# A change to a kernel

A Trainium2 kernel in raw Bass. Each change is traced through the code before it is run; then its result is given, and at the end why.

## The inputs

From the reference program:

~~~python
D_MODEL = 1024
BATCH = 1
SEQ = 1024
DEPTH = 1
D_MIX = D_MODEL
S5_WIDTH = D_MIX // 2
S5_GROUP = 16
S5_GROUPS = S5_WIDTH // S5_GROUP
S5_STATE = 64
ML_WIDTH = D_MIX - S5_WIDTH
ML_HEADS = 4
ML_HEAD_DIM = ML_WIDTH // ML_HEADS
ML_CHUNK = 64
CONV_WIDTH = 4
D_IN = S5_WIDTH + 4 * ML_WIDTH + 2 * ML_HEADS
N_EXPERTS = 32
TOP_K = 4
D_FF = D_MODEL
SWIGLU_LIMIT = 7.0
SWIGLU_ALPHA = 1.702
MOE_BLOCK = 128
RMS_EPS = 1e-5
LN_EPS = 1e-6
kernel_name = "hymba_s5_mlstm_moe_block"
~~~

The reference program's inputs, by name, type and shape:

~~~text
x: float32 [1, 1024, 1024]
norm_mix_g: float32 [1, 1024]
w_in: float32 [1, 1024, 2568]
s5_log_dt: float32 [1, 32]
s5_a_re: float32 [1, 32, 64]
s5_a_im: float32 [1, 32, 64]
s5_b_re: float32 [1, 32, 64, 16]
s5_b_im: float32 [1, 32, 64, 16]
s5_c_re: float32 [1, 32, 16, 64]
s5_c_im: float32 [1, 32, 16, 64]
s5_d: float32 [1, 512]
s5_w_glu: float32 [1, 512, 512]
s5_b_glu: float32 [1, 512]
ml_conv_w: float32 [1, 4, 1024]
ml_conv_b: float32 [1, 1024]
ml_b_gates: float32 [1, 8]
ml_norm_g: float32 [1, 512]
w_out: float32 [1, 1024, 1024]
norm_ffn_g: float32 [1, 1024]
w_router: float32 [1, 1024, 32]
b_router: float32 [1, 32]
w_up: float32 [1, 32, 1024, 2048]
b_up: float32 [1, 32, 2048]
w_down: float32 [1, 32, 1024, 1024]
b_down: float32 [1, 32, 1024]
norm_final_g: float32 [1024]
~~~

## The kernel

This version passes the check below. Parts that the changes do not touch are left out, as marked.

~~~python
from contextlib import ExitStack
import math
import concourse.bass as bass
from concourse import mybir
F32 = mybir.dt.float32
F32R = mybir.dt.float32r
BF16 = mybir.dt.bfloat16
U32 = mybir.dt.uint32
I32 = mybir.dt.int32
ALU = mybir.AluOpType
ACT = mybir.ActivationFunctionType
AX = mybir.AxisListType
P = 128
T = 1024
D = 1024
# ... lines 16 to 19 left out
F = 1024
# ... lines 21 to 33 left out
COLS = WAVES * BLOCKS
# ... lines 35 to 45 left out
NC = T // CH
# ... lines 47 to 52 left out
QUAD = 4
# ... lines 54 to 64 left out
    def sb(name, shape, dt):
        return ctx.enter_context(nc.sbuf_tensor(prefix + name, shape, dt))
# ... lines 67 to 69 left out
    def sem(name):
        sems.append(nc.alloc_semaphore(prefix + name))
        return sems[-1]
# ... lines 73 to 79 left out
    sb, ps, sem = allocators(nc, ctx, "keep_")
    return {
        "h3_out": sem("h3_out"),
        "ident": sb("ident", [P, P], F32),
# ... lines 84 to 90 left out
        "plan": sb("plan", [1, E], I32),
# ... lines 92 to 100 left out
    def sb(name, shape, dt):
        return ctx.enter_context(nc.sbuf_tensor("mix_" + name, shape, dt))
# ... lines 103 to 112 left out
def project(nc, p, u_dram, tabs, lags, rhos, gates_dram, mix, keep):
    with ExitStack() as ctx:
        sb, ps, sem = allocators(nc, ctx, "pr_")
# ... lines 116 to 123 left out
        ident = keep["ident"]
# ... lines 125 to 247 left out
        with nc.Block() as block:
# ... lines 249 to 258 left out
            def _(sp):
                for j in range(TT):
# ... lines 261 to 263 left out
                    if j == 0:
                        sp.dma_start(gain[:, :], p["norm_mix_g"][0:1, :].to_broadcast([P, D])).then_inc(gain_in, 16)
# ... lines 266 to 271 left out
                sp.dma_start(s["dt"][:, :], p["s5_log_dt"][0:1, :].to_broadcast([P, GROUPS])).then_inc(params_in, 16)
# ... lines 273 to 277 left out
                for n in range(PRAW, len(pieces)):
# ... lines 279 to 284 left out
                    if n == PRAW + 1:
# ... lines 286 to 291 left out
                        sp.dma_start(K7, p["s5_d"][0:1, :].rearrange("a (g q) -> a g q", q=GP).to_broadcast([P, GROUPS, GP])).then_inc(d_in, 16)
# ... lines 293 to 303 left out
            def _(pool):
# ... lines 305 to 309 left out
                pool.memset(ident[:, :], 0.0).then_inc(consts_set, 1)
# ... lines 311 to 359 left out
            def _(act):
# ... lines 361 to 378 left out
                def read(m):
                    n, what, i, part = units[m]
                    act.wait_ge(unit_ready, m + 1)
                    bank = acc[m % 4]
                    if what == "qk":
                        at = CONV - 1 + part * 512
                        nc.scalar.copy(mix["qk"][:, i, at:at + 512], bank[:, :]).then_inc(unit_read, 1)
# ... lines 386 to 392 left out
                    elif what == "u":
# ... lines 394 to 396 left out
                        nc.scalar.copy(out, bank[:, :].rearrange("p (c t) -> p c t", t=SUB)).then_inc(unit_read, 1)
                    elif what == "v":
# ... lines 399 to 401 left out
                        nc.scalar.copy(mix["v"][:, 2 * part:2 * part + 2, 2 * i:2 * i + 2, 0:HD],
                                       bank[:, :].rearrange("p (j h e) -> p j h e", j=2, h=2)).then_inc(unit_read, 1)
# ... lines 404 to 410 left out
                def w_out_of(q):
# ... lines 412 to 414 left out
                    bank = ps_t[q % 2][:, :].rearrange("p (g n) -> p g n", g=QUAD)
                    nc.scalar.copy(W3[q % 2][:, :, GN:], bank)
                    nc.scalar.copy(W3[q % 2][:, :, 0:GN], bank[:, :, GN:]).then_inc(w3_done, 1)
# ... lines 418 to 430 left out
                for m in range(FIRST, len(units)):
# ... lines 432 to 449 left out
                    if m == LOG_AT:
# ... lines 451 to 453 left out
                        nc.scalar.activation(f_abs, f_abs, ACT.Exp, scale=-1.0).then_inc(exp_set, 1)
                        act.wait_ge(exp_set, 1)
                        nc.scalar.activation(f_abs, f_abs, ACT.Ln, bias=1.0).then_inc(log_set, 1)
# ... lines 457 to 464 left out
                    if m == COLS_AT:
# ... lines 466 to 468 left out
                        nc.scalar.activation(cols[:, 2, :], ps_c[:, 7 * HC:8 * HC], ACT.Exp, scale=-1.0).then_inc(cols_set, 1)
            @block.tensor
            def _(pe):
                def turn(j):
# ... lines 473 to 525 left out
                for m, (n, what, i, part) in enumerate(units):
# ... lines 527 to 556 left out
                    if m == ENDS_AT:
                        pe.wait_ge(loc_set, 1)
                        pe.transpose(ps_c[0:1, 0:HC], m_rows[:, CH - 1:CH], ident[0:HC, 0:HC])
                        pe.transpose(ps_c[0:1, HC:2 * HC], log_sum[:, CH - 1:CH], ident[0:HC, 0:HC]).then_inc(ends_turned, 1)
                    if m == CARRY_AT:
# ... lines 562 to 564 left out
                        pe.transpose(ps_c[0:HC, 4 * HC:4 * HC + 1], carried[:, 0, :], ident[0:1, 0:1]).then_inc(carried_spread, 1)
# ... lines 566 to 572 left out
            def _(v):
# ... lines 574 to 578 left out
                def mean(j):
                    v.wait_ge(squared, j + 1)
                    v.tensor_scalar(meansq[:, j:j + 1], sumsq[:, j:j + 1], 1.0 / D, RMS_EPS, ALU.mult, ALU.add).then_inc(mean_set, 1)
# ... lines 582 to 655 left out
                def powers():
# ... lines 657 to 685 left out
                    while n < SUB:
                        def spread(tile):
# ... lines 688 to 737 left out
                def fine_and_coarse_turns():
# ... lines 739 to 754 left out
                    while n < NCH // FINE:
                        def spread(tile):
# ... lines 757 to 821 left out
                def over_chunks():
                    v.wait_ge(ends_copied, 1)
                    for h in range(HEADS):
                        own = slice(h * NC, h * NC + NC - 1)
# ... lines 826 to 843 left out
    sb, ps, sem = allocators(nc, ctx, "st_")
# ... lines 845 to 854 left out
        "bank": [ps(f"bank{i}", [P, 512], F32) for i in range(4)],
# ... lines 856 to 859 left out
    for i, at in ((0, GN), (1, 0)):
# ... lines 861 to 864 left out
def mlstm(nc, p, u_dram, tabs, lags, rhos, mix, st, keep):
    with ExitStack() as ctx:
        sb, ps, sem = allocators(nc, ctx, "mlstm_")
        out = sb("out", [P, NC, HEADS, HD + 1], F32)
        ident, m_rows = keep["ident"], mix["m_rows"]
# ... lines 870 to 890 left out
        scale, shift = rstd, denom
        ps_m, ps_s, ps_k = st["bank"][0:3]
        ps_c = [st["bank"][3], ps("ps_c", [P, 512], F32)]
# ... lines 894 to 913 left out
        BATCHES = [slice(0, 2), slice(2, 4), slice(4, 6), slice(6, 7), slice(7, 8)]
# ... lines 915 to 918 left out
        with nc.Block() as block:
# ... lines 920 to 957 left out
            def _(act):
                def weights(c):
# ... lines 960 to 968 left out
                    for h in range(HEADS):
                        ins = nc.scalar.activation(w_inter[:, h, :], by_head(ps_m)[:, h, :], ACT.Exp, scale=-1.0,
                                                   bias=m_before[:, h, c:c + 1])
# ... lines 972 to 978 left out
                def norm(c):
# ... lines 980 to 982 left out
                    for h in range(HEADS):
                        ins = nc.scalar.activation(normed[:, c % 2, h, :], out[:, c, h, 0:HD], ACT.Identity,
                                                   scale=scale[:, c, h:h + 1], bias=shift[:, c, h:h + 1])
# ... lines 986 to 1070 left out
            def _(v):
# ... lines 1072 to 1111 left out
                def key_state(c):
# ... lines 1113 to 1115 left out
                    v.tensor_tensor(k_state[:, c % 2, :, :], by_head(ps_k),
                                    w_state[:, :, c].unsqueeze(2).to_broadcast([P, HEADS, HD]), ALU.mult).then_inc(k_done, 1)
# ... lines 1118 to 1170 left out
    half, k = n // KD, ORDER[n % KD]
    return p["w_out"][0].rearrange("(k p) n -> p k n", p=P)[:, k, half * 512:(half + 1) * 512]
def s5(nc, p, g_dram, tabs, mix, st, keep):
    with ExitStack() as ctx:
        sb, ps, sem = allocators(nc, ctx, "s5_")
# ... lines 1176 to 1203 left out
        def part(q, at):
# ... lines 1205 to 1207 left out
        with nc.Block() as block:
# ... lines 1209 to 1285 left out
            def _(act):
# ... lines 1287 to 1306 left out
                for m, (i, half) in enumerate(units):
# ... lines 1308 to 1310 left out
                    nc.scalar.activation(gate[:, m % 2, :], acc[m % 6][:, :], ACT.Sigmoid, bias=b[:, i:i + 1]).then_inc(gate_done, 1)
# ... lines 1312 to 1348 left out
def project_out_route(nc, p, h3_dram, t_dram, table, mix, keep):
    with ExitStack() as ctx:
        sb, ps, sem = allocators(nc, ctx, "por_")
        HALF = 512
# ... lines 1353 to 1362 left out
        ident = keep["ident"]
# ... lines 1364 to 1413 left out
        two, three, threes, plan_a, plan_b, plan_c, over, over_1 = (
            split_q[0:1, 2 * D - (i + 1) * E:2 * D - i * E] for i in range(8))
# ... lines 1416 to 1418 left out
        bank = [ps(f"bank{j}", [P, HALF], F32) for j in range(TT)]
# ... lines 1420 to 1457 left out
        with nc.Block() as block:
# ... lines 1459 to 1497 left out
            def _(pool):
# ... lines 1499 to 1523 left out
                pool.dma_start(gain, p["norm_ffn_g"][0:1, :].to_broadcast([P, D])).then_inc(gain_in, 16)
# ... lines 1525 to 1541 left out
            def _(act):
                def square_of(j, half, done):
                    nc.scalar.activation(square, h2(j)[:, half * HALF:(half + 1) * HALF], ACT.Square,
                                         scale=1.0 / math.sqrt(D), accum_out=sums[:, half, j:j + 1]).then_inc(done, 1)
# ... lines 1546 to 1594 left out
            def _(pe):
# ... lines 1596 to 1603 left out
                def turn(j):
# ... lines 1605 to 1650 left out
                def bias(j):
# ... lines 1652 to 1705 left out
            def _(v):
# ... lines 1707 to 1715 left out
                def add_left(j):
                    v.wait_ge(x_in[j * X_PARTS // TT], 16)
                    v.wait_ge(used, KD) if j == TT - 1 else v.wait_ge(left_ready, j + 1)
                    v.tensor_tensor(h2(j)[:, 0:HALF], h2(j)[:, 0:HALF], bank[j][:, :], ALU.add).then_inc(left_added, 1)
                def add_right(j):
                    v.wait_ge(ready, j + 1)
                    v.tensor_tensor(h2(j)[:, HALF:], h2(j)[:, HALF:], bank[j % ROT][:, :], ALU.add).then_inc(acc_read, 1)
# ... lines 1723 to 1752 left out
                def place(j):
                    link(v.tensor_scalar(at_expert[:, j, :], top_idxf[:, j, :], float(COLS), None, ALU.mult))
                    v.wait_ge(rank_ready, j + 1)
                    v.tensor_tensor(weighted, onehot4[:, j, :, :],
                                    psR[:, j * E:(j + 1) * E].unsqueeze(1).to_broadcast([P, K4, E]), ALU.mult).then_inc(rank_read, 1)
# ... lines 1758 to 1774 left out
                def add_bias(j):
                    for half in range(2):
# ... lines 1777 to 1779 left out
                        v.tensor_tensor(h2(j)[:, cols], h2(j)[:, cols], bank[u % ROT][:, :], ALU.add).then_inc(acc_read, 1)
# ... lines 1781 to 1785 left out
                def plan_with_bias():
# ... lines 1787 to 1792 left out
                    step(v.tensor_tensor(overs[:, :, :], cnt_f[:, :].unsqueeze(1).to_broadcast([1, 3, E]), over_at[:, :, :], ALU.is_gt))
                    step(v.tensor_tensor(act_f[:, :, :], cnt_f[:, :].unsqueeze(1).to_broadcast([1, WAVES - 1, E]),
# ... lines 1795 to 1815 left out
                    step(v.tensor_tensor(keep["order"][:, :], ord_2[:, :],
                                         threes[:, E - 1:E].to_broadcast([1, (WAVES - 1) * E]), ALU.add))
                    add_bias(6)
                    steps_done()
                    step(v.scalar_tensor_tensor(keep["plan"][:, :], over[:, :], -3.0, plan_c[:, :], ALU.mult, ALU.add))
# ... lines 1821 to 1860 left out
def weights(p, e, j):
    w_up, w_down = p["w_up"][0], p["w_down"][0]
    if j < 8:
        w, half, rows = w_up, (j // 2) % 2 * F + (j // 4) * 512, (j % 2) * 4
    else:
        w, half, rows = w_down, (j % 2) * 512, (j // 2 - 4) * 4
    src = w[bass.ds(e, 1), rows * P:(rows + 4) * P, half:half + 512]
    return src.rearrange("a (k p) n -> p (a k) n", p=P)
def experts(nc, p, t_dram, h3_dram, keep, out):
    with ExitStack() as ctx:
        sb, ps, sem = allocators(nc, ctx, "ex_")
        done_rows = sb("done_rows", [P, 3, D], F32)
# ... lines 1873 to 1875 left out
        hidden = lin
        h_hi = sb("h_hi", [P, PAIR, 8, P], F32R)
# ... lines 1878 to 1883 stand in the diff
        x_hi = sb("x_hi", [P, PAIR, KD, P], F32R)
        x_lo = sb("x_lo", [P, PAIR, KD, P], F32R)
        one = sb("one", [P, 1], F32)
        one_above = sb("one_above", [P, 1], F32)
        places, ident, nowhere, x_rows = keep["places"], keep["ident"], keep["nowhere"], keep["x_rows"]
        end_rows = sb("end_rows", [P, 2, D], F32)
# ... lines 1890 to 1919 left out
        g_first_seeded, g_seeded, l_seeded = sem("g_first_seeded"), sem("g_seeded"), sem("l_seeded")
# ... lines 1921 to 1923 left out
        y_a_read = sem("y_a_read")
        y_b_read = sem("y_b_read")
# ... lines 1926 to 1932 stand in the diff
        squared = sem("squared")
        eps_added = sem("eps_added")
# ... lines 1935 to 1947 left out
        final_gain = end_rows[:, 0, :]
# ... lines 1949 to 1953 left out
        BATCHES = [slice(0, 4), slice(4, 6), slice(6, 8)]
        def final_tile(j):
            if j < 3:
                return done_rows[:, j, :]
            if j == 3:
# ... lines 1959 to 1964 stand in the diff
        def turns(kind, blocks):
            return 4 * blocks - (2 if kind is LAST else 0)
        def x_turn_no(kind, b):
            return 2 * (b if kind is ALONE else b - 1)
        def h_turn_no(kind, half, blocks):
            return 2 * (blocks if kind is ALONE else blocks - 1) + half * blocks
# ... lines 1971 to 1986 left out
        def passes(eng, e, body):
            plan = eng.value_load(keep["plan"][0:1, bass.ds(e, 1)], min_val=1, max_val=8 * 2 * E + 7)
            n = eng.snap(plan >> 3)
            with eng.If((plan & 1) > 0):
                body(n, e, 2, plan)
            with eng.If((plan & 4) > 0):
                body(n, e, 2, plan, AHEAD, True)
            with eng.If((plan & 2) > 0):
                body(n + paired(plan), e, 1, plan)
        def passes_of_pe(eng, e, body):
            plan = eng.value_load(keep["plan"][0:1, bass.ds(e, 1)], min_val=1, max_val=8 * 2 * E + 7)
            n = eng.snap(plan >> 3)
            with eng.If((plan & 5) > 0):
                body(n, e, 2, plan, AHEAD, eng.snap(plan & 1))
            with eng.If((plan & 2) > 0):
# ... lines 2002 to 2006 left out
        def single_follows(e, plan):
            return 1 if e is LAST_E else (plan & 2) >> 1
        def last_passes(eng, body):
            e = LAST_E
            plan = eng.value_load(keep["plan"][0:1, e:e + 1], min_val=1, max_val=8 * 2 * E + 7)
            n = eng.snap(plan >> 3)
            with eng.If((plan & 1) > 0):
                with eng.If((plan & 2) > 0):
                    body(n, e, 2, plan, AHEAD)
                with eng.Else():
                    body(n, e, 2, plan, LAST)
            with eng.If((plan & 2) > 0):
                body(n + (plan & 1), e, 1, plan, LAST)
        def more_items(eng, body, end=None, most=None):
            if most is None:
                most = eng.value_load(keep["most"][0:1, 0:1], min_val=0, max_val=T)
            with eng.If(most > SLOTS):
                for w in range(1, WAVES):
                    with eng.Fori(0, E) as e:
                        at = (w - 1) * E
                        more = eng.value_load(keep["more"][0:1, bass.ds(e + at, 1)], min_val=0, max_val=1)
                        with eng.If(more > 0):
                            n = eng.value_load(keep["order"][0:1, bass.ds(e + at, 1)], min_val=E,
# ... lines 2030 to 2032 left out
                if end is not None:
                    end()
        with nc.Block() as block:
            @block.sync
            def _(sp):
# ... lines 2038 to 2040 left out
                def final_load(j):
                    sp.dma_start(final_tile(j), h3_t[:, j, :]).then_inc(final_in[j], 16)
                def final_store(j, before):
# ... lines 2044 to 2049 stand in the diff
                        if j == 4:
                            sp.wait_ge(lo_done, n * CHUNKS + (LOW + RAW_USED))
                        final_load(j)
                    for j in range(TT):
                        final_store(j, 0)
                    sp.wait_ge(stored, 16 * TT)
                    sp.wait_ge(rows_out, 16 * blocks)
                    sp.sem_inc(rows_written, 1)
                def norm_again():
                    sp.wait_ge(all_added, 1)
                    for j in range(TT):
                        final_load(j)
                    for j in range(TT):
                        final_store(j, TT)
                    sp.wait_ge(stored, 2 * 16 * TT)
                def one_pass(n, e, blocks, plan, kind=None, small=False):
                    if e is LAST_E:
                        for j in range(EARLY):
                            load(n, e, j)
                    else:
                        n = sp.snap(n)
                        with sp.If(n > 0):
                            for j in range(EARLY):
                                load(n, e, j)
                    for j in range(EARLY, CHUNKS):
# ... lines 2075 to 2083 stand in the diff
                    for j in range(CHUNKS):
                        load(n, e, j)
                more_items(sp, later, norm_again)
            @block.gpsimd
# ... lines 2088 to 2093 stand in the diff
                    pool.tensor_tensor(passed[:, :], ident[:, 0:1], ident[:, 0:1], ALU.add).then_inc(passed_done, 1)
                def gather(n, at, second, turn):
                    pool.tensor_copy(gather_at[:, 0:1], places[:, bass.ds(at, 1), 0:1].rearrange("p b o -> p (b o)"))
                    pool.tensor_copy(gather_at[:, 1:2], places[:, bass.ds(second, 1), 0:1].rearrange("p b o -> p (b o)")).then_inc(gather_set, 1)
                    pool.wait_ge(gather_set, n + 1)
                    pass_on(turn)
                    for b in range(PAIR):
                        pool.indirect_dma_start(
# ... lines 2102 to 2110 stand in the diff
                    pool.wait_ge(scatter_set, n + 1)
                    pool.wait_ge(y_a_read, n + 2)
                    pool.wait_ge(y_b_read, n + 2)
                    pass_on(turn + 1)
                    for b in range(PAIR):
                        to = scatter_at[:, b, 0:1] if b < blocks else nowhere[:, 0:1]
                        pool.indirect_dma_start(
                            out=h3_dram, out_offset=bass.IndirectOffsetOnAxis(ap=to, axis=0),
                            in_=y[:, b, :], in_offset=None, bounds_check=last_token, oob_is_err=False,
                            compute_op=ALU.add).then_inc(y_free[b], 16)
                def carry_on(turn):
                    if turn > 1:
                        pool.wait_ge(carried, turn - 1)
                    pool.tensor_tensor(carry[:, :], ident[:, 0:1], ident[:, 0:1], ALU.add).then_inc(carried, 1)
                def power(i, again):
                    part = BATCHES[i]
                    pool.wait_ge(squared, again * TT + part.stop)
                    pool.tensor_scalar(mean[:, part], mean[:, part], RMS_EPS, None, ALU.add).then_inc(eps_added, 1)
                    pool.wait_ge(eps_added, 2 + i + again * len(BATCHES))
                    pool.tensor_tensor(rstd[:, part], mean[:, part], neg_half[:, 0:part.stop - part.start], ALU.pow).then_inc(rstd_set, 1)
                def add_rows(b, blocks):
                    to = scatter_at[:, b, 0:1] if b < blocks else nowhere[:, 0:1]
                    pool.indirect_dma_start(
                        out=h3_dram, out_offset=bass.IndirectOffsetOnAxis(ap=to, axis=0),
# ... lines 2135 to 2140 stand in the diff
                    pool.tensor_copy(scatter_at[:, 0:1, :], places[:, bass.ds(at, 1), :])
                    pool.tensor_copy(scatter_at[:, 1:2, :], places[:, bass.ds(second, 1), :]).then_inc(scatter_set, 1)
# ... lines 2143 to 2146 left out
                    pass_on(turn + 1)
                    for b in range(blocks):
                        pool.indirect_dma_start(
# ... lines 2150 to 2157 stand in the diff
                    pool.wait_ge(y_b_read, n + 2)
                    carry_on(1)
                    for j in range(TT):
# ... lines 2161 to 2172 stand in the diff
                        pool.indirect_dma_start(
                            out=out_rows, out_offset=bass.IndirectOffsetOnAxis(ap=scatter_at[:, b, 0:1], axis=0),
                            in_=x_rows[:, b, :], in_offset=None, bounds_check=last_token, oob_is_err=False).then_inc(rows_out, 16)
                def one_pass(n, e, blocks, plan, kind=AHEAD, small=False):
                    n = pool.snap(n)
                    follows = single_follows(e, plan) if blocks == 2 and kind is AHEAD else 0
                    own = pool.snap(e * COLS + (paired(plan) if blocks == 1 else 0))
                    second = pool.snap(own + three_blocks(plan) + 1)
                    after = pool.snap(e * COLS + COLS - follows * (COLS - 1))
                    if kind is AHEAD:
# ... lines 2183 to 2203 stand in the diff
                pool.memset(one_above[SMALL:P, :], 0.0).then_inc(ones_set, 1)
                pool.wait_ge(ones_set, 3)
# ... lines 2206 to 2214 left out
                last = pool.snap((plan >> 3) + ((plan >> 1) & (plan & 1)))
                last_passes(pool, one_pass)
# ... lines 2217 to 2229 stand in the diff
                def norm_again():
                    carry_on(2)
# ... lines 2232 to 2239 left out
            def _(act):
# ... lines 2241 to 2255 left out
                def h_high(n, kind, half, blocks, small):
                    for b in range(blocks):
# ... lines 2258 to 2260 left out
                        nc.scalar.activation(h_hi[:, b, 4 * half:4 * half + 4, 0:rows],
                                             ps_t[i % 2][:, :].rearrange("p (k t) -> p k t", k=4)[:, :, 0:rows],
                                             ACT.Copy, scale=1.0 / ALPHA).then_inc(
                                           t_hi, count_of(kind, blocks, i))
                def silu(n, half, blocks, small):
# ... lines 2266 to 2268 left out
                    for b in range(blocks):
                        if small and b:
                            act.wait_ge(glu_done, n * 10 + (4 * half + 2))
# ... lines 2272 to 2292 stand in the diff
                    nc.scalar.copy(under[0:SMALL, j % 4 // 2 if j < 8 else j % 2, :], bank[SMALL:P, :]).then_inc(glu_done, 1)
                def y_out(n, j, read, blocks, small):
# ... lines 2295 to 2297 left out
                    for b in range(blocks):
# ... lines 2299 to 2301 left out
                        ins = nc.scalar.activation(y[:, b, col:col + 512], y_bank(j, b, blocks)[:, :], ACT.Copy,
                                                   scale=scatter_at[:, b, 1:2].bitcast(F32))
                    ins.then_inc(read, 1)
                def square(j, again):
# ... lines 2306 to 2308 left out
                    nc.scalar.activation(junk, final_tile(j), ACT.Square, scale=D ** -0.5,
                                         accum_out=mean[:, j:j + 1]).then_inc(squared, 1)
                def square_row(b):
                    act.wait_ge(row_added, b + 1)
                    act.wait_ge(squared, TT)
                    if b:
# ... lines 2315 to 2324 stand in the diff
                    if kind is not ALONE:
                        hi(n, SPLIT - 1, True)
                    act.wait_ge(lin_read, n * 4)
                    act.wait_ge(y_b_read, n + 1)
                    if blocks == 2:
                        seed_l(ps_l[0], 0)
                        seed_l(ps_l[1], 0, small).then_inc(l_seeded, 1)
                    else:
                        seed_l(ps_l[0], 0).then_inc(l_seeded, 1)
# ... lines 2334 to 2341 stand in the diff
                            seed_g(ps_g[0], 1)
                            seed_g(ps_g[1], 1, small).then_inc(g_seeded, 1)
                        if blocks == 2 and j == 4:
# ... lines 2345 to 2352 stand in the diff
                            under_out(n, j, l_bank(j // 4, 1, blocks))
                        if small and j in (10, 11):
# ... lines 2355 to 2357 left out
                        if kind is AHEAD and j == 10:
# ... lines 2359 to 2366 left out
                        if j + SPLIT < CHUNKS or (kind is AHEAD and j < CHUNKS - 1):
                            hi_ahead(n, j + SPLIT)
                        if j == 9 and kind is AHEAD:
                            x_high(n, kind, blocks, 0, next_turn_no(blocks))
                        if kind is LAST and j in (6, 7, 8):
                            for t in range(4 if j == 8 else 2):
                                square(2 * j - 12 + t, 0)
# ... lines 2374 to 2380 stand in the diff
                hi(0, 1, False)
                for half in range(2):
# ... lines 2383 to 2385 left out
                act.wait_ge(primed, 1)
                act.wait_ge(ones_set, 3)
# ... lines 2388 to 2409 stand in the diff
                more_items(act, later, norm_again)
            @block.vector
            def _(v):
# ... lines 2413 to 2443 left out
                def fold(n, to, i, turn):
                    v.wait_ge(glu_done, n * 10 + turn)
# ... lines 2446 to 2467 left out
                def scale(j, again):
                    v.wait_ge(rstd_set, again * len(BATCHES) + 1 + [j < batch.stop for batch in BATCHES].index(True))
                    v.wait_ge(final_in[j], 32 if again else 16)
                    v.scalar_tensor_tensor(final_tile(j), final_tile(j), rstd[:, j:j + 1], final_gain,
                                           ALU.mult, ALU.mult).then_inc(result_set, 1)
                def norm_all_but_last(n, blocks):
                    v.wait_ge(final_gain_in, 16)
                    for j in range(TT):
                        scale(j, 0)
# ... lines 2477 to 2482 left out
                    for b in range(blocks):
                        v.scalar_tensor_tensor(x_rows[:, b, :], x_rows[:, b, :], row_rstd[:, b:b + 1], final_gain,
                                               ALU.mult, ALU.mult).then_inc(row_done, 1)
                def item(n, kind, blocks, small=False):
                    if kind is not ALONE:
                        for b in range(1, blocks):
                            x_low(n, kind, blocks, b, x_turn_no(kind, b), small)
                        lo(n, SPLIT - 1)
                    for j in range(CHUNKS):
                        if small and j in (1, 5):
                            gate_fold(n, j // 4, blocks)
                        if j in (3, 7):
                            hide(n, j // 4, blocks, small)
                        if j in (6, 8):
                            h_low(n, kind, j // 8, blocks, small)
                        if small and j >= 10:
                            y_fold(n, j, blocks)
                        if j + SPLIT < CHUNKS or (kind is AHEAD and j < CHUNKS - 1):
                            lo(n, j + SPLIT)
                        if j == 9 and kind is AHEAD:
                            x_low(n, kind, blocks, 0, next_turn_no(blocks))
                    if kind is LAST:
                        norm_all_but_last(n, blocks)
# ... lines 2506 to 2514 left out
                def one_pass(n, e, blocks, plan, kind=AHEAD, small=False):
                    item(v.snap(n), kind, blocks, small)
# ... lines 2517 to 2519 left out
                def later(n, e, w, blocks):
                    n = v.snap(n)
                    for j in range(SPLIT):
                        lo(n, j)
                    for b in range(blocks):
                        x_low(n, ALONE, blocks, b, x_turn_no(ALONE, b))
                    item(n, ALONE, blocks)
                def norm_again():
                    for j in range(TT):
                        scale(j, 1)
                more_items(v, later, norm_again)
            @block.tensor
            def _(pe):
                def bank(n, kind, blocks, i):
# ... lines 2534 to 2538 left out
                def x_turn(n, kind, blocks, b, i):
                    pe.wait_ge(x_full[b], n * 16 + (16 if i < next_turn_no(blocks) else 32))
                    for half in range(2):
                        to = bank(n, kind, blocks, i + half)
                        for k in range(4):
                            mm = pe.transpose(to[:, k * P:(k + 1) * P],
                                              x_rows[:, b, (4 * half + k) * P:(4 * half + k + 1) * P], ident[:, :])
                        mm.then_inc(t_full, count_of(kind, blocks, i + half))
                def h_turn(n, kind, half, blocks):
                    pe.wait_ge(hidden_done, n * 4 + (half + 1))
                    for b in range(blocks):
                        i = h_turn_no(kind, half, blocks) + b
                        to = bank(n, kind, blocks, i)
                        for k in range(4):
                            mm = pe.transpose(to[:, k * P:(k + 1) * P], hidden[:, row(half, b, blocks), k * P:(k + 1) * P],
                                              ident[:, :])
                        mm.then_inc(t_full, count_of(kind, blocks, i))
                def low_rows(to, lo_in, b, part, s):
                    for k in range(4):
                        pe.matmul(to[:, :], lo_in[:, b, 4 * part + k, :], w_hi[:, s, k, :], start=False, stop=False,
                                  skip_group_check=True)
                def multiply(n, kind, j, blocks, full, mine):
# ... lines 2561 to 2563 left out
                    part = j % 2 if up else j // 2 - 4
# ... lines 2565 to 2578 left out
                    elif j in (2, 6):
                        pe.wait_ge(l_seeded, n * 2 + (j // 4 + 1))
                    for b in mine:
                        if j == 0:
                            if kind is AHEAD or kind is LAST:
# ... lines 2584 to 2597 left out
                        for k in range(4):
                            kk = 4 * part + k
                            first = kk == 0 and not up
                            last = part == 1 and k == 3
                            if b and k == 3:
                                if full is None:
                                    low_rows(to, lo_in, b, part, s)
                                else:
                                    with pe.If(full > 0):
                                        low_rows(to, lo_in, b, part, s)
# ... lines 2608 to 2616 left out
                def item(n, kind, blocks, full=None):
                    if blocks == 2:
                        for b in range(2):
                            for j in range(2):
                                multiply(n, kind, j, blocks, full, (b,))
                    for j in range(2 * (blocks - 1), CHUNKS):
                        multiply(n, kind, j, blocks, full, range(blocks))
                        if j == 5:
                            h_turn(n, kind, 0, blocks)
                        if j == 8:
                            h_turn(n, kind, 1, blocks)
                        if j == 9 and kind is AHEAD:
                            x_turn(n, kind, blocks, 0, next_turn_no(blocks))
# ... lines 2630 to 2659 left out
        return nc.dram_tensor(name, shape, F32, kind="Internal").ap()
# ... lines 2661 to 2698 left out
~~~

## The check

Each version is built for the chip and then run in the instruction-level simulator with its race detector on. The run must end, and the outputs must be finite and agree with the reference within bounds. A version can fail by a data race, a semaphore race, a deadlock, NaN or inf, wrong values, a read of memory that it has not written, or a refusal by the build. The simulator fills memory that was never written with NaN and refuses most reads of bytes that still belong to an earlier tile.

## Change 1, to the kernel above

~~~diff
--- before.py
+++ after.py
@@ -1878,6 +1878,8 @@
         h_lo = sb("h_lo", [P, PAIR, 8, P], F32R)
         y = sb("y", [P, PAIR, D], F32)
         bias = sb("bias", [P, 2 * F], F32)
+        bias_row = sb("bias_row", [P, 512], F32)
+        spread = sb("spread", [P, 1], F32)
         late = sb("late", [P, RAW - EARLY, 4, 512], F32)
         w_hi = sb("w_hi", [P, SPLIT, 4, 512], F32R)
         w_lo = sb("w_lo", [P, SPLIT, 4, 512], F32R)
@@ -1926,7 +1928,8 @@
         x_full = [sem(f"x_full{b}") for b in range(PAIR)]
         y_free = [sem(f"y_free{b}") for b in range(PAIR)]
         passed_done = sem("passed_done")
-        bias_in = sem("bias_in")
+        first_bias_in, bias_in = sem("first_bias_in"), sem("bias_in")
+        bias_spread, spread_go = sem("bias_spread"), sem("spread_go")
         y_zeroed = sem("y_zeroed")
         final_gain_in = sem("final_gain_in")
         final_in = [sem(f"final_in{j}") for j in range(TT)]
@@ -1959,6 +1962,12 @@
                 return end_rows[:, 1, :]
             return raw(j // 2 - 2)[:, j % 2 * 2:j % 2 * 2 + 2, :].rearrange("p a n -> p (a n)")
         MAIN = E
+        QUARTERS = 4
+        def bias_quarter(part, half):
+            return bias[:, (2 * part + half) * 512:(2 * part + half + 1) * 512]
+        def load_bias(eng, e, done):
+            eng.dma_start(bias_row[0:P:P // QUARTERS, :],
+                          p["b_up"][0][bass.ds(e, 1), :].rearrange("a (q c) -> (a q) c", q=QUARTERS)).then_inc(done, 16)
         FILLS, FIRST = 8, 2
         USED, LOW, LAST_E = 1, RAW, E - 1
         AHEAD, LAST, ALONE = "the next pass's first block too", "no next pass", "all blocks its own"
@@ -2044,6 +2053,7 @@
                     sp.wait_ge(result_set, before + j + 1)
                     sp.dma_start(out_t[:, j, :], final_tile(j)).then_inc(stored, 16)
                 def norm_all_but_last(n, blocks):
+                    sp.dma_start(final_gain, p["norm_final_g"].rearrange("(a d) -> a d", a=1).to_broadcast([P, D])).then_inc(final_gain_in, 16)
                     for b in range(PAIR):
                         sp.wait_ge(y_free[b], n * 16 + 16)
                     for j in range(TT):
@@ -2075,9 +2085,9 @@
                         load(n, e, j)
                     if kind is LAST:
                         norm_all_but_last(n, blocks)
+                load_bias(sp, 0, first_bias_in)
                 with sp.Fori(0, E - 1) as e:
                     passes(sp, e, one_pass)
-                sp.dma_start(final_gain, p["norm_final_g"].rearrange("(a d) -> a d", a=1).to_broadcast([P, D])).then_inc(final_gain_in, 16)
                 sp.wait_ge(h3_out, 16 * TT)
                 last_passes(sp, one_pass)
                 def later(n, e, w, blocks):
@@ -2088,6 +2098,17 @@
             def _(pool):
                 last_token = pool.to_reg(T - 1)
                 pool.memset(neg_half[:, :], -0.5).then_inc(eps_added, 1)
+                def spread_bias(n, turn):
+                    pool.wait_ge(passed_done, turn)
+                    if n is None:
+                        pool.wait_ge(first_bias_in, 16)
+                    else:
+                        pool.wait_ge(bias_in, n * 16)
+                        pool.wait_ge(l_seeded, n * 2)
+                    pool.tensor_tensor(spread[0:16, :], ident[0:16, 0:1], ident[0:16, 0:1], ALU.add).then_inc(spread_go, 1)
+                    for part, half in ((0, 0), (1, 0), (0, 1), (1, 1)):
+                        q = 2 * part + half
+                        pool.partition_broadcast(bias_quarter(part, half), bias_row[32 * q:32 * q + 1, :]).then_inc(bias_spread, 1)
                 def pass_on(turn):
                     if turn is not None:
                         pool.wait_ge(passed_done, turn)
@@ -2102,9 +2123,10 @@
                             out=x_rows[:, b, :], out_offset=None, in_=t_dram,
                             in_offset=bass.IndirectOffsetOnAxis(ap=gather_at[:, b:b + 1], axis=0),
                             bounds_check=last_token, oob_is_err=False).then_inc(x_full[b], 16)
-                def scatter(n, at, second, turn, blocks):
+                def scatter(n, at, second, turn, blocks, spread_to):
                     for b in range(PAIR):
                         pool.wait_ge(y_free[b], n * 16 + 16)
+                    pool.wait_ge(bias_spread, n * QUARTERS + spread_to)
                     pass_on(turn)
                     pool.tensor_copy(scatter_at[:, 0:1, :], places[:, bass.ds(at, 1), :])
                     pool.tensor_copy(scatter_at[:, 1:2, :], places[:, bass.ds(second, 1), :]).then_inc(scatter_set, 1)
@@ -2135,6 +2157,7 @@
                         in_=y[:, b, :], in_offset=None, bounds_check=last_token, oob_is_err=False,
                         compute_op=ALU.add).then_inc(y_free[b], 16)
                 def last_pass(n, at, second, turn, blocks):
+                    pool.wait_ge(bias_spread, n * QUARTERS + QUARTERS)
                     for b in range(PAIR):
                         pool.wait_ge(y_free[b], n * 16 + 16)
                     pass_on(turn)
@@ -2150,8 +2173,6 @@
                             out=x_rows[:, b, :], out_offset=None, in_=h3_dram,
                             in_offset=bass.IndirectOffsetOnAxis(ap=scatter_at[:, b, 0:1], axis=0),
                             bounds_check=last_token, oob_is_err=False).then_inc(back_in[b], 16)
-                    if blocks == 1:
-                        add_rows(1, blocks)
                     for i in range(len(BATCHES)):
                         power(i, 0)
                     pool.wait_ge(y_a_read, n + 2)
@@ -2161,12 +2182,12 @@
                         pool.wait_ge(final_in[j], 16)
                     for b in range(blocks):
                         pool.wait_ge(back_in[b], 16)
-                    for b in range(blocks):
-                        add_rows(b, blocks)
+                    add_rows(0, blocks)
                     pool.wait_ge(row_squared, blocks)
                     pool.tensor_scalar(row_mean[:, 0:blocks], row_mean[:, 0:blocks], RMS_EPS, None, ALU.add).then_inc(row_eps_added, 1)
                     pool.wait_ge(row_eps_added, 1)
                     pool.tensor_tensor(row_rstd[:, 0:blocks], row_mean[:, 0:blocks], neg_half[:, 0:blocks], ALU.pow).then_inc(row_rstd_set, 1)
+                    add_rows(1, blocks)
                     pool.wait_ge(row_done, blocks)
                     pool.wait_ge(stored, 16 * TT)
                     for b in range(blocks):
@@ -2183,21 +2204,25 @@
                         pool.wait_ge(t_full, n * FILLS + (FIRST + 2 * (blocks - 1)))
                         for b in range(PAIR):
                             pool.wait_ge(x_full[b], n * 16 + 16)
+                        pool.wait_ge(bias_spread, n * QUARTERS + QUARTERS)
                         pass_on(n * 4 + 2)
+                        load_bias(pool, pool.snap(e + 1 - follows), bias_in)
                         if e is LAST_E:
                             skip = 1
                         else:
                             skip = follows | three_blocks(pool.value_load(
                                 keep["plan"][0:1, bass.ds(e + 1, 1)], min_val=1, max_val=8 * 2 * E + 7))
                         gather(n + 1, after, pool.snap(after + 1 + skip), n * 4 + 3)
+                        spread_bias(pool.snap(n + 1), n * 4 + 4)
                     if kind is LAST:
                         last_pass(n, own, second, n * 4 + 2, blocks)
                     else:
-                        scatter(n, own, second, n * 4 + 4, blocks)
+                        scatter(n, own, second, n * 4 + 4, blocks, 2 * QUARTERS)
                 pass_on(None)
                 first_plan = pool.value_load(keep["plan"][0:1, 0:1], min_val=1, max_val=8 * 2 * E + 7)
                 gather(0, 0, pool.snap(three_blocks(first_plan) + 1), 1)
-                pool.wait_ge(passed_done, 2)
+                spread_bias(None, 2)
+                pool.wait_ge(bias_spread, QUARTERS)
                 pool.memset(one[:, :], 1.0).then_inc(ones_set, 1)
                 pool.memset(one_above[0:SMALL, :], 1.0).then_inc(ones_set, 1)
                 pool.wait_ge(ones_set, 2)
@@ -2217,13 +2242,18 @@
                 def later(n, e, w, blocks):
                     n = pool.snap(n)
                     pool.wait_ge(rows_written, 1)
+                    pool.wait_ge(bias_spread, n * QUARTERS)
+                    pool.tensor_tensor(spread[0:16, :], ident[0:16, 0:1], ident[0:16, 0:1], ALU.add).then_inc(spread_go, 1)
+                    load_bias(pool, e, bias_in)
+                    spread_bias(n, n * 4)
+                    pool.wait_ge(bias_spread, n * QUARTERS + QUARTERS)
                     at = e * COLS + (w * BLOCKS + (PAIR if blocks == 1 else 0))
                     pool.wait_ge(t_full, n * FILLS + FIRST)
                     for b in range(PAIR):
                         pool.wait_ge(x_full[b], n * 16)
                     pass_on(n * 4)
                     gather(n, at, at + 1, n * 4 + 1)
-                    scatter(n, at, at + 1, n * 4 + 2, blocks)
+                    scatter(n, at, at + 1, n * 4 + 2, blocks, QUARTERS)
                     if blocks == 1:
                         for b in range(PAIR):
                             pool.wait_ge(y_free[b], n * 16 + 32)
@@ -2272,21 +2302,15 @@
                         ins = nc.scalar.activation(glu[:, row(half, b, blocks), :], g_bank(half, b, blocks)[:, :],
                                                    ACT.Silu, scale=ALPHA)
                     ins.then_inc(glu_done, 1 if small else 4 + 2 * half)
-                def load_bias(e):
-                    act.dma_start(bias[:, :], p["b_up"][0][bass.ds(e, 1), :].to_broadcast([P, 2 * F])).then_inc(bias_in, 16)
-                def load_next_bias(n, e_next):
-                    act.wait_ge(l_seeded, n * 2 + 2)
-                    load_bias(e_next)
                 def seed_g(bank, half, above=False):
                     scale = one_above[:, 0:1] if above else 1.0
-                    return nc.scalar.activation(bank[:, :], bias[:, half * 512:half * 512 + 512], ACT.Copy, scale=scale)
+                    return nc.scalar.activation(bank[:, :], bias_quarter(0, half), ACT.Copy, scale=scale)
                 def seed_l(bank, half, above=False):
                     plus = one_above[:, 0:1] if above else one[:, 0:1]
                     scale = one_above[:, 0:1] if above else 1.0
-                    return nc.scalar.activation(bank[:, :], bias[:, F + half * 512:F + half * 512 + 512], ACT.Identity,
-                                                bias=plus, scale=scale)
+                    return nc.scalar.activation(bank[:, :], bias_quarter(1, half), ACT.Identity, bias=plus, scale=scale)
                 def seed_first(n):
-                    act.wait_ge(bias_in, n * 16 + 16)
+                    act.wait_ge(bias_spread, n * QUARTERS + 1)
                     seed_g(ps_g[0], 0).then_inc(g_first_seeded, 1)
                 def under_out(n, j, bank):
                     act.wait_ge(chunk_used, n * CHUNKS + (USED + j + 1))
@@ -2315,10 +2339,11 @@
                         act.wait_ge(row_squared, b)
                     nc.scalar.activation(junk, x_rows[:, b, :], ACT.Square, scale=D ** -0.5,
                                          accum_out=row_mean[:, b:b + 1]).then_inc(row_squared, 1)
-                def item(n, kind, blocks, e_next, small=False):
+                def item(n, kind, blocks, small=False):
                     if kind is not ALONE:
                         for b in range(1, blocks):
                             x_high(n, kind, blocks, b, x_turn_no(kind, b), SMALL if small else P)
+                    act.wait_ge(bias_spread, n * QUARTERS + QUARTERS)
                     if blocks == 2:
                         act.wait_ge(glu_done, n * 10)
                         seed_g(ps_g[1], 0, small).then_inc(g_seeded, 1)
@@ -2334,8 +2359,6 @@
                         act.wait_ge(glu_done, n * 10)
                         seed_g(ps_g[1], 1).then_inc(g_seeded, 2)
                         seed_l(ps_l[1], 1).then_inc(l_seeded, 1)
-                        if kind is AHEAD:
-                            load_next_bias(n, e_next)
                     for j in range(CHUNKS):
                         if blocks == 2 and j == 2:
                             act.wait_ge(glu_done, n * 10 + 3)
@@ -2345,8 +2368,6 @@
                             act.wait_ge(lin_read, n * 4 + 2)
                             seed_l(ps_l[0], 1)
                             seed_l(ps_l[1], 1, small).then_inc(l_seeded, 1)
-                            if kind is AHEAD:
-                                load_next_bias(n, e_next)
                         if small and j in (1, 5):
                             under_out(n, j, g_bank(j // 4, 1, blocks))
                         if small and j in (3, 7):
@@ -2374,7 +2395,6 @@
                     if kind is LAST:
                         for b in range(blocks):
                             square_row(b)
-                load_bias(0)
                 nc.scalar.activation(warm[:, :], ident[:, 0:1], ACT.Silu).then_inc(y_a_read, 1)
                 nc.scalar.copy(warm2[:, :], ident[:, 0:1]).then_inc(y_b_read, 1)
                 hi(0, 0, False)
@@ -2388,22 +2408,19 @@
                 seed_first(0)
                 hi(0, 2, False)
                 def one_pass(n, e, blocks, plan, kind=AHEAD, small=False):
-                    e_next = e + 1 - single_follows(e, plan) if blocks == 2 else e + 1
-                    item(act.snap(n), kind, blocks, e_next, small)
+                    item(act.snap(n), kind, blocks, small)
                 with act.Fori(0, E - 1) as e:
                     passes(act, e, one_pass)
                 last_passes(act, one_pass)
                 def later(n, e, w, blocks):
                     n = act.snap(n)
-                    act.wait_ge(l_seeded, n * 2)
-                    load_bias(e)
                     for j in range(SPLIT):
                         hi(n, j, True)
                     for b in range(blocks):
                         x_high(n, ALONE, blocks, b, x_turn_no(ALONE, b))
                     act.wait_ge(glu_done, n * 10)
                     seed_first(n)
-                    item(n, ALONE, blocks, None)
+                    item(n, ALONE, blocks)
                 def norm_again():
                     for j in range(TT):
                         square(j, 1)
~~~

### Trace

1. Hunks in order.
   - Buffers: `bias_row` [P,512] F32 (2048 B per partition) and `spread` [P,1] F32 (4 B) are new.
   - Semaphores: `first_bias_in`, `bias_spread` and `spread_go` are new.
   - Helpers: `bias_quarter` slices `bias`; `load_bias` fills partitions 0, 32, 64, 96 of `bias_row`.
   - SP: the `final_gain` load moves into `norm_all_but_last`; SP loads the bias of expert 0.
   - Pool: `spread_bias` is new; `scatter` and `last_pass` wait on `bias_spread`.
   - `last_pass`: `add_rows(1, ...)` moves behind the `row_rstd` computation for either block count.
   - AHEAD pass: `load_bias`, then `gather`, then `spread_bias(n + 1)`. Start-up and `later` get the same pieces.
   - ACT: bias DMAs are removed, seeds read `bias_quarter`, waits move from `bias_in` to `bias_spread`, and `e_next` is gone.

2. Do the shapes and indices agree? `b_up[0][ds(e,1), :]` is [1,2048]. With q=4, "(a q) c" gives [4,512]. `bias_row[0:P:32, :]` names 4 partitions of 512. The partition step is in dim 0, where the Trainium skill's DMA page takes partitions from. Row q lands on partition 32q. Part 1, half 0 is q=2, columns 1024:1536, equal to the old `F + 0`. Part 0, half 1 is q=1, columns 512:1024, equal to the old `half * 512`. The four quarters match the old slices.

3. Is each operand legal? `partition_broadcast` reads [1,512] at partitions 0, 32, 64, 96 in SBUF and writes [128,512] in SBUF, and no PSUM is touched. Cross-partition work belongs to GpSimd. The input partitions have been written by the DMA; unwritten partitions of `bias_row` are not named. The printed lines do not show the builder's exact rules for `partition_broadcast`, so some risk of a refusal stays. The `spread` op uses partitions 0:16 of SBUF tensors.

4. Do the `bias_in` counts match? Pass 0 uses `first_bias_in` >= 16, from SP alone. Pass n (AHEAD) issues load number n+1, so `bias_in` ends at 16(n+1); `spread_bias(n+1)` waits for (n+1)*16. For n=0 that is 16, for n=15 it is 256. LAST loads nothing. If the last pass is N-1, loads number N-1; `later` at n=N makes it N and waits for 16N. Only one such load is in flight at a time, so a partial increment of another DMA cannot fill the count.

5. Do the `bias_spread` counts match? Start: 4. After AHEAD pass n: 4(n+2). ACT in pass n waits for 4n+1 in `seed_first` and 4n+4 in `item`. Quarter (0,0), the one `seed_first` reads, is broadcast first. `scatter` in AHEAD waits for 4n+8, met after `spread_bias(n+1)`. LAST waits for 4n+4. `later` at n=N starts at 4N, waits for that, and gets 4N+4 for its `scatter` with `spread_to` of 4. All are reached and none is overrun.

6. Do the `passed_done` turns still fit? Start: `pass_on(None)` gives 1, `gather(...,1)` gives 2, and `spread_bias(None, 2)` waits for 2. Pass 0: `pass_on(2)` gives 3, `gather` with 3 gives 4, `spread_bias` waits for 4, `scatter` turns 4 and 5 give 6. Pass 1 starts with 6 = 4+2. Pass 15 starts at 62 and ends at 66. LAST ends at 4n+4, which is 4N for `later`; there `spread_bias(n, n*4)` fits, and three more helpers use 4N to 4N+3.

7. Can the DMA overwrite `bias_row` while a broadcast reads it? In pass n, `pool.wait_ge(bias_spread, n * QUARTERS + QUARTERS)` stands before `load_bias`; that is the fourth broadcast of set n. It also covers cores that lag, because completion of a Pool instruction needs all eight Q7 cores. `later` waits for n*4 before its load. Closed.

8. Can a broadcast overwrite `bias` while ACT still reads it? `spread_bias(n+1)` waits for `l_seeded` >= 2n+2. With two blocks the second increment follows the j==4 seeds; the g seeds were issued earlier on the same strict-FIFO ACT queue. With one block `seed_l(ps_l[1], 1)` is the last seed. The next reader, `seed_first(n+1)`, waits for 4(n+1)+1. Closed both ways.

9. Is there a cycle? Pool in pass n holds `scatter(n)` behind `l_seeded` 2n+2. ACT reaches it at j=4 with two blocks and before the chunk loop with one; before that it needs, among others, `bias_spread` 4n+4 (given in pass n-1), `lin_read`, `glu_done` and x rows from `gather(n)`. None needs `scatter(n)`. ACT's `y_out` may need `scatter_set` of pass n, but the printed seeding sites precede the down-projection chunks. `spread_bias(n)` comes before `scatter(n-1)` and waits for seeds of pass n-1 only. No cycle shows.

10. Is `spread` written twice unordered? Between two main passes the wait for 4n+4 lies between the writes, and those broadcasts follow the `spread` op on the same core queue. In `later`, one `spread` write precedes `load_bias` and another is in `spread_bias`, with no wait on `spread_go` between. The `bias_in` wait is on a DMA whose descriptors Pool generates after the first op. The skill's GPSIMD page has core k serve its own 16 partitions in order, so both writes are core 0's; a strict detector could still object. That path runs only under `most > SLOTS`. The mean load is 1024*4/32 = 128 per expert, but `SLOTS` is left out. This stays a small risk. `spread_go` has no waiter in the printed lines.

11. Does the moved `final_gain` load still happen once and in time? `last_passes` reaches LAST once, for plan bit 1 without 2 or in the bit 2 branch. The vector waits for `final_gain_in` 16 before its first `scale`. SP waits for nothing from that scale before issuing the load. The load now lies after `sp.wait_ge(h3_out, ...)`, which is a stronger order than before.

12. Does moving `add_rows(1)` break the tail? `row_squared` comes from ACT after `row_added`; neither shown line needs `y_free`. `y_free[1]` still gets one 16 for this pass, whether the target is real rows or `nowhere`. The `back_in` and `final_in` waits stand before both adds, so no read of `h3_dram` meets them; SP's `y_free` waits are n*16+16, from the previous pass. `later` waits for n*16+16 again, which both adds supply. Closed.

13. Removed ACT pieces: `load_next_bias` also held `l_seeded` n*2+2 before the DMA; Pool now holds it before the broadcast. `pool.snap(e + 1 - follows)` at `LAST_E` with two blocks gives 31; for e=30 with no follower it gives 31. Both are in range. If e has a single block following, it reloads its own expert, as needed.

14. Space and layout: growth is 2052 B per partition before padding. The total cannot be formed, since `RAW`, `SPLIT` and several buffers are left out. Buffers after `bias` shift, so which of them overlie the previous phase's stores still guarded by `h3_out` cannot be checked either.

15. Weighing. The counts, ranges and orders close on the main path. The riskiest new access is the Pool broadcast into `bias` over ACT's seeds, closed by `pool.wait_ge(l_seeded, n * 2)`. What remains is possible only: unseen space, overlap after the shift, broadcast legality, and the double `spread` write in `later`. The forecast is that the version passes.

Verdict before the run: it passes the check (chance of passing: 72 in 100).

### Result

The version failed with a data race.

~~~text
RaceCondition: Serialization hazard (Pool instruction with Q7 core 4 reading SBUF partitions 64-79 then Pool instruction with Q7 core 0 reading SBUF partitions 64-79): the earlier instruction completes at semaphore $126 >= 16 and engine Pool has only waited for $126 >= 0 when the current instruction issues; two Q7 cores both reading, or both writing, the same 16 SBUF partitions at the same time can corrupt data and hang the Pool engine (seen on trn2 hardware). Make the Pool engine wait for the earlier instruction's completion before it issues the current one.
Earlier instruction:
I-7000 :  PL DMACopy out=[dt.float32@keep_x_rows_set:[[2048, 128], [1, 1024]]] in=[dt.float32@t_set:[[1024, 1024], [1, 1024]], dt.uint32@ex_gather_at_set:[[2, 128], [1, 1]], R[Pool_val_1023_6964]] queue=qPoolDynamic mode=Copy oob_is_err=False cce_op=AluOpType.bypass single_packet=False ant_dge_precooked=False  update:S[ex_x_full0]+=16
Current instruction:
I-7006 :  PL PartitionBroadcast out=[dt.float32@ex_bias_set+1024:[[2048, 128], [1, 512]]] in=[dt.float32@ex_bias_row_set+32768:[[512, 1], [1, 512]]] isa_opcode=240 verify=True op_name=PartitionBroadcast _channels=128  update:S[ex_bias_spread]++1
~~~

## Trying a fix

I-7000, the start-up `gather` for b=0, reads `gather_at` with core 4 on partitions 64-79 and completes at `ex_x_full0` ($126) >= 16. I-7006, writing `bias` from 1024, is quarter q=2; it reads `bias_row[64:65, :]`, where core 0 counts from the operand's start. `spread_bias(None, 2)` waits for `passed_done`, whose second increment precedes the gather DMAs, so Pool has waited for $126 >= 0 only. The new broadcasts set it off. With the broadcast sources left at partitions 32, 64 and 96, a repair must supply completion of every earlier offset-reading DMA. The callers know the counts: `x_full` 16 at start-up and n*16+32 in AHEAD. AHEAD also leaves the scatter of pass n-1 open, hence `y_free` n*16+16; `later` needs `x_full` n*16 and `y_free` n*16+16.

~~~diff
--- before.py
+++ after.py
@@ -2214,4 +2214,7 @@
                                 keep["plan"][0:1, bass.ds(e + 1, 1)], min_val=1, max_val=8 * 2 * E + 7))
                         gather(n + 1, after, pool.snap(after + 1 + skip), n * 4 + 3)
+                        for b in range(PAIR):
+                            pool.wait_ge(x_full[b], n * 16 + 32)
+                            pool.wait_ge(y_free[b], n * 16 + 16)
                         spread_bias(pool.snap(n + 1), n * 4 + 4)
                     if kind is LAST:
@@ -2222,4 +2225,6 @@
                 first_plan = pool.value_load(keep["plan"][0:1, 0:1], min_val=1, max_val=8 * 2 * E + 7)
                 gather(0, 0, pool.snap(three_blocks(first_plan) + 1), 1)
+                for b in range(PAIR):
+                    pool.wait_ge(x_full[b], 16)
                 spread_bias(None, 2)
                 pool.wait_ge(bias_spread, QUARTERS)
@@ -2243,4 +2248,7 @@
                     n = pool.snap(n)
                     pool.wait_ge(rows_written, 1)
+                    for b in range(PAIR):
+                        pool.wait_ge(x_full[b], n * 16)
+                        pool.wait_ge(y_free[b], n * 16 + 16)
                     pool.wait_ge(bias_spread, n * QUARTERS)
                     pool.tensor_tensor(spread[0:16, :], ident[0:16, 0:1], ident[0:16, 0:1], ALU.add).then_inc(spread_go, 1)
~~~

Both gather DMAs, and the previous pass's scatters, are complete before core 0 reads partition 32, 64 or 96. The waits ask only for DMAs already issued; `scatter` waits for the same `y_free` count directly afterwards, so a cycle is unlikely. The first 16 of `y_free` likely comes from left-out start-up lines. The patch adds no bytes. A Pool read in those left-out lines, or a second hazard between broadcasts, could still show. Chance of passing: 77 in 100.

The patched version passed the check.

The start-up wait on `x_full[0]` is the one that removes the reported pair, and the run no longer reports it; the patched version was not run on a chip. The patch cures the fault, since Pool waits for completion before the broadcasts. It gives up their overlap with the gathers and the previous scatters. The `y_free` waits and those in `later` were not tested alone. In `later`, the `rows_out` DMAs of `last_pass` are awaited only through SP's `rows_written`.

## Why change 1 failed

The rule that decides the case comes from the message: two Q7 cores may not both read, or both write, the same 16 SBUF partitions at once. An indirect DMA's offset read counts until its own semaphore is reached, and a wait on a Pool instruction issued before that DMA does not cover it.

Before the change, ACT's DMA with `to_broadcast` filled `bias`, and the printed Pool compute instructions read operands that start at partition 0, so each group was read by the same core every time. The q = 0 source still is. The fault matters on a chip: the message reports that it can corrupt data and hang the Pool engine, seen on trn2 hardware.

The trace in hindsight. Step 3 left out the deciding question. It listed sources "at partitions 0, 32, 64, 96" and went on with "Cross-partition work belongs to GpSimd", without asking which core reads each row. Step 10 used "core k serve its own 16 partitions", which fits `spread[0:16, :]` because that operand starts at 0; carried over to the broadcasts, it hides the fault.

Step 7 guarded the broadcasts' reads of `bias_row` against the next load, but no step paired a broadcast with the indirect DMAs that Pool had just issued. Step 15 was therefore false in saying that the orders close on the main path, and its list of what remains lacks this hazard. Step 6 counted the `passed_done` turns without noting that `pass_on(turn)` precedes the indirect DMAs.

The patched version puts no new wait between the two `spread` writes in `later` that step 10 left open. The printed lines do not show that this run entered `later`, so the pass does not settle that suspicion.

To carry over. Count the Q7 cores of a Pool compute instruction from the start partition of each operand. Where a different core reads a 16-partition group that an earlier Pool instruction reads, or writes one that it writes, Pool must wait for the earlier instruction's completion first. This holds whichever of the two starts off partition 0, and an indirect DMA's offset read counts as a read.
